# A change to a kernel

A Trainium2 kernel in raw Bass. Each change is traced through the code before it is run; then its result is given, and at the end why.

## The inputs

From the reference program:

~~~python
D_MODEL = 1024
BATCH = 1
SEQ = 256
DEPTH = 2
CHUNK = 64
EPS = 1e-6
GM_WIDTH = 1024
GM_GROUPS = 4
GM_BLOCK = 128
MLA_HEADS = 8
MLA_NOPE = 128
MLA_ROPE = 64
MLA_VDIM = 128
MLA_QK_DIM = MLA_NOPE + MLA_ROPE
MLA_Q_RANK = 384
MLA_KV_RANK = 256
MLA_WIDTH = MLA_HEADS * MLA_VDIM
ROPE_THETA = 10000.0
Q_BLOCK = 128
LRU_WIDTH = 1280
LRU_BLOCKS = 16
LRU_BW = LRU_WIDTH // LRU_BLOCKS
LRU_C = 8.0
CONV_W = 4
IN_SIZES = (GM_WIDTH, GM_WIDTH, GM_WIDTH, MLA_Q_RANK, MLA_KV_RANK, MLA_ROPE, MLA_WIDTH,
            LRU_WIDTH, LRU_WIDTH, D_MODEL, D_MODEL, D_MODEL)
N_IN = sum(IN_SIZES)
N_A = DEPTH // 2
N_B = DEPTH - N_A
POOL_WINDOWS = (2, 4, 8, 16)
POOL_GROUP = D_MODEL // len(POOL_WINDOWS)
N_HEADS = 16
HEAD_DIM = 64
N_KV_GROUPS = 4
HEADS_PER_GROUP = N_HEADS // N_KV_GROUPS
CMP_STRIDE = 16
CMP_LEN = 2 * CMP_STRIDE
CMP_HIDDEN = 128
SLC_BLOCK = 64
N_SELECT = 16
WINDOW = 512
Q_BLOCK_2 = 64
N_BRANCH = 3
ROPE_THETA_2 = 500000.0
ROT_DIM = HEAD_DIM // 4
D_FF = 2816
def setup_inputs(seed=0):
    out = dict(first_inputs(seed))
    for name, value in second_inputs(seed + 1).items():
        if name != "x":
            out[name + "_2"] = value
    return out
def setup_inputs(seed=0):
    import zlib
    import numpy as np
    out = dict(_drawn_inputs(seed))
    spreads = {}
    factors = {'gm_ln_g': 4.464,
     'gm_ln_b': 4.127,
     'gm_bs': 3.979,
     'mla_q_norm_g': 8.0,
     'mla_kv_norm_g': 8.0,
     'lru_b_a': 42.332,
     'lru_b_x': 24.612,
     'norm_kv_2': 8.0,
     'cmp_pos_k_2': 8.0,
     'cmp_pos_v_2': 4.129,
     'ffn_conv_b_2': 4.882,
     'norm_ple_2': 8.0}
    for name, (base, spread) in spreads.items():
        noise = np.random.default_rng([zlib.crc32(name.encode()), seed]).standard_normal(out[name].shape)
        drawn = base * np.exp(spread * noise) if base else spread * noise
        out[name] = __import__('jax').numpy.asarray(drawn.astype(out[name].dtype))
    for name, factor in factors.items():
        out[name] = (out[name] * factor).astype(out[name].dtype)
    return out
~~~

## The kernel

This version passes the check below. Parts that the changes do not touch are left out, as marked.

~~~python
import math
from collections import defaultdict
from contextlib import ExitStack
import numpy as np
import concourse.bass as bass
from concourse import mybir
F32 = mybir.dt.float32
F32R = mybir.dt.float32r
I32 = mybir.dt.int32
ACT = mybir.ActivationFunctionType
ALU = mybir.AluOpType
AX = mybir.AxisListType
P = 128
D = 1024
TOK = 256
TT = TOK // P
KT = D // P
L = 2
EPS = 1e-6
GM = 1024
GM_GROUPS = 4
QR, KVR, ROPE, NOPE, VD, HEADS = 384, 256, 64, 128, 128, 8
QKD = NOPE + ROPE
LRU = 1280
LT = LRU // P
# ... lines 26 to 38 left out
SW = 256
PIECE = 1024
RING = 6
SHIFT = 16
FF = 2816
FT = FF // P
# ... lines 45 to 68 left out
def weight_slots():
    out = []
    for l in range(L):
# ... lines 72 to 75 left out
    for l in range(L):
        out += [(8, 256)] * FT + ([(2, 512)] + [(4, 512)] * 5) * 2 + [(4, 512)] * 4
# ... lines 78 to 80 left out
SLOTS = STEPS = weight_slots()
# ... lines 82 to 85 left out
def place(slot):
    k, n = SLOTS[slot]
    return SHIFT if k in (3, 8) else 0
def halves(k):
    return (0, (k + 1) // 2), ((k + 1) // 2, k)
# ... lines 91 to 97 stand in the diff
NCONST = _at
def shape_constants():
    c = np.zeros((P, NCONST), np.float32)
    def put(name, value):
        c[:, CONST[name][0]:CONST[name][1]] = value
    put("ident", np.eye(P))
    put("ones", 1.0)
    s = np.zeros((P, P))
# ... lines 106 to 108 left out
    put("swap1", s)
    s = np.zeros((P, P))
# ... lines 111 to 113 left out
    put("swap2", s)
    inv = (np.float32(10000.0) ** (-np.arange(0, 64, 2, dtype=np.float32) / np.float32(64))).astype(np.float32)
    ang = (np.arange(TOK, dtype=np.float32)[None, :] * inv[:, None]).astype(np.float32)
    put("cos1", np.tile(np.cos(ang), (4, 1)))
    put("sin1", np.concatenate([-np.sin(ang), np.sin(ang)] * 2))
    q = np.arange(P)[:, None]
# ... lines 120 to 126 stand in the diff
    put("cmo1", np.where(e <= q + P, 0.0, -1e30))
    put("cmo0", np.where(e <= q, 0.0, -1e30))
    put("eps", EPS)
    d = np.arange(P) % 64
    inv2 = (np.float32(500000.0) ** (-np.arange(0, 16, 2, dtype=np.float32) / np.float32(16))).astype(np.float32)
    f = np.zeros((P, 4), np.float32)
    f[:, 0] = np.where(d < 16, inv2[d % 8], 0.0)
    f[:, 1] = np.where(d < 8, -1.0, np.where(d < 16, 1.0, 0.0))
    put("freq", f)
    t = np.arange(TOK)
    pools = []
    for win in (2, 4, 8, 16):
        a = ((t[:, None] <= t[None, :]) & (t[:, None] > t[None, :] - win)) / np.minimum(t[None, :] + 1, win)
        a = (a - np.eye(TOK)).astype(np.float32)
        pools += [a[0:P, 0:TOK], a[P:TOK, P:TOK]]
    return np.concatenate([c] + pools, axis=1)
LAYER_ROWS = (("pre", KT), ("qn", 3), ("kvn", 2), ("cw", CONV1 * LT), ("cb", LT),
              ("ba", LT), ("bx", LT), ("lam", LT))
ROW = {}
# ... lines 146 to 172 left out
    def bank(self, ring, j=0):
# ... lines 174 to 178 left out
def program(nc, slots, ins, out):
    ctx = ExitStack()
    with ctx:
        def sb(name, shape, dt=F32):
            return ctx.enter_context(nc.sbuf_tensor(name, shape, dt))
        def overlay(*plans):
# ... lines 185 to 188 left out
                        t = scope.enter_context(nc.sbuf_tensor(name or f"pad{number}_{len(made)}", shape, dt))
                        made[name or f"pad{number}_{len(made)}"] = t
# ... lines 191 to 196 stand in the diff
        cell = sb("cell", [P, 1])
        sink = sb("sink", [P, 8])
        decay = sb("decay", [P, L, LT])
        dt1 = sb("dt1", [P, 4, L, LT])
# ... lines 201 to 208 stand in the diff
        raw = [landing[f"raw{b}"] for b in range(RING)]
        w_lo = [sb(f"w_lo{b}", [P, PIECE + SHIFT], F32R) for b in range(RING)]
        hf = sb("hf", [P, 2, TOK])
        o = overlay(
            [("R", [P, LT, TOK], F32), ("I", [P, LT, TOK], F32),
             ("cqv", [P, 5, TOK], F32), ("c_hi", [P, 5, TOK], F32R), ("c_lo", [P, 5, TOK], F32R),
# ... lines 215 to 236 stand in the diff
             ("pb", [P, 2], F32), ("kcz", [P, 2, NG, 16], F32), ("posi", [P, TOK], I32), ("kcd", [P, 64], F32)],
            [kb(17), ("ident_r", [P, P], F32R), ("causal_r", [P, P], F32R), ("rtmp", [P, 2, TOK], F32),
             ("om", [P, 2, TT, 256], F32), ("otmp", [P, 2, 256], F32), ("Tc", [P, TT, NH, 16], F32)],
            [kb(28), ("q2", [P, KT, TOK], F32), ("kr2", [P, 4, TOK], F32), ("kz", [P, 2, 4, 2, TOK], F32),
             ("h2_hi", [P, KT, TOK], F32R), ("h2_lo", [P, KT, TOK], F32R), ("gtT", [P, TOK], F32), ("tcT", [P, NG, TOK], F32),
             kb(1), ("w1", [P, 2, 16, P], F32), ("cc", [P, 2 * NG + 1, TOK], F32), ("w2", [P, 2, P], F32), ("ge", [P, 4, 60], F32),
             ("ang", [P, 4, TOK], F32), ("vcz", [P, NG, 256], F32)],
            [kb(56), ("t1T", [P, 4, 4, P], F32), ("t0T", [P, 4, 2, P], F32)],
            [kb(78), ("T1", [P, 2, 4, 2, TOK], F32), ("T0", [P, 2, 4, 2, P], F32)],
            [kb(103), (None, [P, 496], F32), ("TcP", [P, TT, NH, 32], F32)],
        )
        ps = [ctx.enter_context(nc.psum_tensor(f"bank{b}", [P, 512], F32)) for b in range(8)]
        sems = {n: ctx.enter_context(nc.semaphore(n)) for n in (
            [f"raw_full{b}" for b in range(RING)] + ["hi_done", "w_split", "w_begun"]
            + [f"full{b}" for b in range(8)] + [f"free{b}" for b in range(8)]
            + ["const_in", "const_first", "x_in0", "x_in1", "post_in", "final_in", "rows_zero", "rows_in", "rows_first", "rows_pool", "par_ready", "x_part", "sq_part",
# ... lines 253 to 257 left out
               "tanh_ready", "gates_ready", "sqrt_ask", "sqrt_done", "m_f", "m_ready", "gate_ready", "decay_part",
# ... lines 259 to 261 left out
               "o_split", "final_ready", "nsa_zero", "masks_r", "h2_ready", "t_max", "tc_ready", "tc_exp", "tc_done", "o_ready", "pool_in", "pos_set", "ht_hi", "ht_ready"])}
# ... lines 263 to 265 left out
        q, qr, kn, vm, kr, krz, xc, zc = o["q"], o["qr"], o["kn"], o["vm"], o["kr"], o["krz"], o["xc"], o["zc"]
        S1, S0, p0T, p1T, zb, yb_hi, yb_lo = (o[k] for k in ("S1", "S0", "p0T", "p1T", "zb", "yb_hi", "yb_lo"))
        vT, lng, lnb, uz, yc_hi, yc_lo = (o[k] for k in ("vT", "lng", "lnb", "uz", "yc_hi", "yc_lo"))
        rec = o["rec"]
        G, ya_hi, ya_lo, ws, wsT, bs = (o[k] for k in ("G", "ya_hi", "ya_lo", "ws", "wsT", "bs"))
# ... lines 271 to 276 left out
        p_in, pf, p_hi, p_lo, pool_a, pt = (o[k] for k in ("p_in", "pf", "p_hi", "p_lo", "pool_a", "pt"))
        y2_hi, y2_lo, ua, ug, sg = (o[k] for k in ("y2_hi", "y2_lo", "ua", "ug", "sg"))
# ... lines 279 to 283 left out
        ident_r, causal_r, h2_hi, h2_lo, gtT = (o[k] for k in ("ident_r", "causal_r", "h2_hi", "h2_lo", "gtT"))
# ... lines 285 to 288 left out
        def piece_of(slot, half):
            piece = 2 * slot + half
            k0, k1 = halves(SLOTS[slot][0])[half]
            return piece, piece % RING, (k1 - k0) * SLOTS[slot][1]
        def weights(t, slot, b, size=PIECE):
            first = place(slot) if b % 2 == 0 else SHIFT - place(slot)
            return t[b][:, first:first + size]
# ... lines 296 to 298 left out
        def _(sp):
# ... lines 300 to 404 left out
            for t in range(TT):
                for half in range(2):
                    cols = slice(half * 512, (half + 1) * 512)
                    sp.wait_ge(sems["out_ready"], 2 * t + half + 1)
                    sp.dma_start(out[0, t * P:(t + 1) * P, cols], m_t[:, t, cols]).then_inc(sems["stored"], 16)
# ... lines 410 to 424 left out
        def _(pool):
# ... lines 426 to 477 left out
            pool.wait_ge(sems["yc_ready"], LT * L)
# ... lines 479 to 493 left out
            pool.wait_ge(sems["f_ready"], 2 + FT)
# ... lines 495 to 500 left out
            pool.wait_ge(sems["sq_part"], 4 + 8 * L + 16)
            pool.dma_start(final_b[:, :], ins["norm_final_2"].partition_broadcast(P)).then_inc(sems["final_in"], 16)
        @block.tensor
        def _(pe):
# ... lines 505 to 511 left out
            def three(out_, lh, ll, rh, rl, start, stop, begins=False):
                first = pe.matmul(out_, lh, rh, start=start, stop=False)
                if begins:
                    begun(first)
                pe.matmul(out_, lh, rl, start=False, stop=False)
                return pe.matmul(out_, ll, rh, start=False, stop=stop)
            def plain(c0, width=P):
                return lambda t, k, n: t[:, k * n + c0:k * n + c0 + width]
            def features(j, job, cols, act, k0=0, start=True, stop=True, ready=None, tiles=KT,
                         only=(0, 1), last_use=True, width=P):
# ... lines 522 to 524 left out
                banks = [w.bank("J", job + t) for t in range(len(cols))]
# ... lines 526 to 530 left out
                for half, k, ka in parts:
                    if k == ka:
                        b = half_ready(slot, half)
                    if ready:
                        pe.wait_ge(sems[ready], w.value(ready, k0 + k + 1 - tiles))
                    for t, col in enumerate(cols):
# ... lines 537 to 540 left out
                        if k == parts[-1][1] and stop:
                            mm.then_inc(sems[f"full{banks[t]}"], 1)
            def queries(j, job):
                slot = w.n["S"] + j
                for half, n in ((0, 2), (1, 1)):
                    banks = [w.bank("J", job + 2 * half + t) for t in range(n)]
# ... lines 547 to 556 left out
            def tokens(j, job, act, k0=0, start=True, stop=True, ready=None, tiles=KT, only=(0, 1)):
                slot = w.n["S"] + j
                k_tiles, n = SLOTS[slot]
                banks = [w.bank("J", job + t) for t in range(TT)]
                if start and 0 in only:
                    for t, bank in enumerate(banks):
                        pe.wait_ge(free[bank], w.turn("J", job + t))
                for half in only:
                    ka, kb = halves(k_tiles)[half]
                    b = half_ready(slot, half)
                    for k in range(ka, kb):
                        if ready:
                            pe.wait_ge(sems[ready], w.value(ready, k0 + k + 1 - tiles))
                        for t in range(TT):
                            hi, lo = (a[:, k0 + k, t * P:(t + 1) * P] for a in act)
                            cols = slice((k - ka) * n, (k - ka + 1) * n)
                            mm = three(ps[banks[t]][:, 0:n], hi, lo, weights(w_hi, slot, b)[:, cols], weights(w_lo, slot, b)[:, cols],
                                       start and k == 0, stop and k == k_tiles - 1, k == ka and t == 0)
                            if stop and k == k_tiles - 1:
                                mm.then_inc(sems[f"full{banks[t]}"], 1)
            def tokens_in_turn(parts, job, act, between=None):
                for t in range(TT):
                    bank = w.bank("J", job + t)
                    if parts[0][1] == 0:
                        pe.wait_ge(free[bank], w.turn("J", job + t))
                    for j, k0 in parts:
                        if between and (t, j) == (1, parts[1][0]):
                            between()
                        slot = w.n["S"] + j
                        k_tiles, n = SLOTS[slot]
                        for half, (ka, kb) in enumerate(halves(k_tiles)):
                            b = half_ready(slot, half)
                            first_piece = (j, half) == (parts[0][0], 0)
                            for k in range(ka, kb):
                                hi, lo = (a[:, k0 + k, t * P:(t + 1) * P] for a in act)
                                cols = slice((k - ka) * n, (k - ka + 1) * n)
                                mm = three(ps[bank][:, 0:n], hi, lo, weights(w_hi, slot, b)[:, cols], weights(w_lo, slot, b)[:, cols],
                                           k0 + k == 0, (j, k) == (parts[-1][0], k_tiles - 1),
                                           k == ka and first_piece == (t == 0))
                    mm.then_inc(sems[f"full{bank}"], 1)
# ... lines 597 to 643 left out
            def keys_values(j, job, act):
                slot = w.n["S"] + j
                bs_ = [half_ready(slot, half) for half in range(2)]
                hi, lo = ([weights(t, slot, b).rearrange("p (h n) -> p h n", h=4) for b in bs_] for t in (w_hi, w_lo))
                for t in range(4):
                    bank = w.bank("J", job + t)
                    pe.wait_ge(free[bank], w.turn("J", job + t))
                    for k in range(2):
                        mm = three(acc(bank), hi[k][:, t, 0:NOPE], lo[k][:, t, 0:NOPE],
                                   act[0][:, k, :], act[1][:, k, :], k == 0, k == 1)
                    mm.then_inc(sems[f"full{bank}"], 1)
                for t in range(TT):
                    bank = w.bank("J", job + 4 + t)
                    pe.wait_ge(free[bank], w.turn("J", job + 4 + t))
                    for k in range(2):
# ... lines 659 to 665 stand in the diff
            pe.wait_ge(sems["rows_first"], 16 * len(FIRST_ACT))
            pe.wait_ge(sems["rows_pool"], 16 * len(FIRST_POOL))
            transposes([rows[:, 0, :]])
            for l in range(L):
                turn_x(between=16 if l else 0)
                for i in range(5):
                    features(0, 0, TWO, h, ready="h_ready")
# ... lines 673 to 690 left out
                pe.wait_ge(sems["conv_ready"], w.taken("conv_ready", LT))
                pe.wait_ge(sems["gate_in"], w.taken("gate_in", 16 * 2 * len(gate_pieces())))
                for t in range(LT):
# ... lines 694 to 776 left out
                def half_wide(act, between=None):
                    for k in range(2):
                        tokens(k, 0, act, k0=4 * k, start=k == 0, stop=k == 1)
# ... lines 780 to 782 left out
                def spatial(tiles):
                    for t in tiles:
                        b = side()
                        for n in range(TT):
                            mm = pe.matmul(ps[b][:, n * P:(n + 1) * P], vT[:, n, t * P:(t + 1) * P],
                                           wsT[:, t * GM_GROUPS // KT, :], start=True, stop=True)
# ... lines 789 to 795 left out
                wide_square("a", (ya_hi, ya_lo), "y_ready")
                wide_square("gb", h)
                wide_square("b", (yb_hi, yb_lo))
                pe.drain().then_inc(sems["b_used"], w.given("b_used"))
                wide_square("gc", h)
                w.go("yc_ready", LT)
# ... lines 802 to 806 left out
                for n in range(2):
                    for j, (k, tiles) in enumerate(PROJ_C):
                        if n == 1 and j == 2:
                            turn_merged(0)
                        tokens(j, 2 * n, (yc_hi, yc_lo), k0=k, start=j == 0, stop=j == 2,
                               ready=None if n else "yc_ready", tiles=LT)
# ... lines 813 to 828 stand in the diff
                pe.wait_ge(sems["p_ready2"], l + 1)
                bs_ = [half_ready(w.n["S"], half) for half in range(2)]
                for u, (n, t) in enumerate(QUARTERS):
                    bank = w.bank("J", u)
                    pe.wait_ge(free[bank], w.turn("J", u))
                    for k in range(2):
                        hi, lo = (a[:, 2 * l + k, t * P:(t + 1) * P] for a in (p_hi, p_lo))
                        cols = slice(n * 512, (n + 1) * 512)
                        mm = three(ps[bank][:, :], hi, lo, weights(w_hi, w.n["S"], bs_[k])[:, cols], weights(w_lo, w.n["S"], bs_[k])[:, cols],
# ... lines 838 to 841 left out
            for t in range(TT):
                pe.wait_ge(sems["x_part"], 4 * (L - 1) + 2 * t + 2)
                turn_token(t, x)
            turned_all()
            def pooled(g):
# ... lines 847 to 849 left out
                for t in range(TT):
                    for k in range(2):
                        pe.wait_ge(sems["h_ready"], w.value("h_ready", 2 * g + k + 1 - KT))
                        slot = w.n["S"]
                        cols = slice((2 * (g % 2) + k) * SW, (2 * (g % 2) + k + 1) * SW)
                        tok = slice(t * P, (t + 1) * P)
                        mm = three(ps[bank][:, t * SW:(t + 1) * SW], h_hi[:, 2 * g + k, tok], h_lo[:, 2 * g + k, tok],
                                   weights(w_hi, slot, b)[:, cols], weights(w_lo, slot, b)[:, cols], k == 0, k == 1, g % 2 == 0 and t == 0 and k == 0)
# ... lines 858 to 885 left out
            def gate_by_token():
                at = w.n["ht_ready"]
                banks = [w.bank("J", t) for t in range(TT)]
                def piece(half, t):
                    slot = w.n["S"]
                    b = half_ready(slot, half)
                    ka, kb = halves(SLOTS[slot][0])[half]
                    if half == 0:
                        pe.wait_ge(free[banks[t]], w.turn("J", t))
# ... lines 895 to 901 stand in the diff
                turn_tile(1)
                piece(1, 0)
# ... lines 904 to 912 stand in the diff
                    ple_product(1)
                turn_x()
                for i in range(FT // 2):
                    features(0, 0, TWO, h, ready="h_ready")
                    features(1, 2, TWO, h)
                    w.go("S", 2), w.go("J", 4)
                w.go("f_ready", FT)
                for n in range(2):
                    for j, (k, tiles) in enumerate(DOWN[:4] if n else DOWN):
                        tokens(j, 2 * n, (y2_hi, y2_lo), k0=k, start=j == 0, stop=j == 5,
                               ready=None if n else "f_ready", tiles=FT)
                    if n:
                        tokens_in_turn([(4, DOWN[4][0]), (5, DOWN[5][0])], 2, (y2_hi, y2_lo), first_tile)
# ... lines 926 to 929 left out
            k0 = w.n["K"]
            def job(name):
                assert w.n["K"] == k0 + NSA_AT[name], name
# ... lines 933 to 1046 left out
            def project2(groups, order, turn=None):
                for g in groups:
                    pe.wait_ge(sems["o_split"], g + 1)
                    for half in range(2):
# ... lines 1051 to 1053 left out
                        for at, (n, t) in enumerate(order):
                            u = QUARTERS.index((n, t))
                            bank = w.bank("J", u)
                            if k == 0:
# ... lines 1058 to 1064 stand in the diff
            query(0)
            b = job("gates")
            pe.wait_ge(free[gate_job % 4], gate_job // 4 + 2)
# ... lines 1068 to 1077 left out
            pe.wait_ge(sems["masks_r"], 1)
# ... lines 1079 to 1123 left out
        def _(act):
            w = Walk(act, "act")
            def hi(j, half, ahead=2):
                slot = w.n["S"] + j + ahead
                if slot < len(SLOTS):
                    piece, b, size = piece_of(slot, half)
                    act.wait_ge(sems[f"raw_full{b}"], landed(piece))
                    act.copy(weights(w_hi, slot, b, size), weights(raw, slot, b, size)).then_inc(sems["hi_done"], 1)
# ... lines 1132 to 1158 left out
            def root(t):
                act.wait_ge(sems["sq_part"], w.value("sq_part"))
                act.wait_ge(sems["sq_bias"], w.taken("sq_bias"))
                act.activation(st[:, 6 + t:7 + t], st[:, 2 * t + 1:2 * t + 2], ACT.Sqrt, bias=st[:, 4 + t:5 + t],
                               scale=1.0 / D).then_inc(sems["root"], w.given("root"))
            def split_h(gain, keep=None):
                for k in range(KT):
# ... lines 1166 to 1170 left out
                    act.activation(h_hi[:, k, :], ps[b][:, (k // 4) * TOK:(k // 4 + 1) * TOK], ACT.Identity, scale=gain(k))\
                        .then_inc(sems["h_hi_done"], w.given("h_hi_done"))
                w.go("h_ready", KT)
                if keep:
                    keep()
                    act.wait_ge(sems["h_ready"], w.value("h_ready"))
                    for k in range(4):
                        act.activation(m[:, k:k + 5:4, :], ps[w.bank("K", k)][:, :].rearrange("p (a n) -> p a n", a=2),
                                       ACT.Identity).then_inc(free[w.bank("K", k)], 1)
# ... lines 1180 to 1182 left out
            def split_token(t, gain):
                for k in range(KT):
                    b = w.bank("K", k % 2)
                    if k < 2:
                        act.wait_ge(full[b], w.turn("K", k))
# ... lines 1188 to 1194 stand in the diff
            act.wait_ge(sems["rows_zero"], 1)
            for name, n in FIRST_ACT:
                act.dma_start(rows[ROW[name]:ROW[name] + n, 0, :], layer_rows(0, name)).then_inc(sems["rows_first"], 16)
# ... lines 1198 to 1213 left out
            def high_yc(i, tile0):
                t = dyn(i, 1, tile0)
                act.wait_ge(sems["yc_f"], w.taken("yc_f"))
                act.copy(yc_hi[:, t, :], R[:, t, :]).then_inc(sems["yc_hi_done"], w.given("yc_hi_done"))
            for l in range(L):
# ... lines 1219 to 1221 left out
                for i in range(5):
# ... lines 1223 to 1227 left out
                    for n in range(2):
                        hi(0, n)
                        first_of("J", n, xc[:, dyn(i, 2, n), :], ACT.Identity,
                                 bias=par[:, bass.ds(l * P + (i * 2 + (ROW["cb"] + n)), 1)],
                                 scale=par[:, bass.ds(l * P + (i * 2 + (ROW["cw"] + 3 * LT + n)), 1)])
# ... lines 1233 to 1252 left out
                for t in range(LT):
# ... lines 1254 to 1259 left out
                    if t == 4:
                        for k in range(5):
                            act.wait_ge(sems["cq_f"], w.taken("cq_f"))
                            act.copy(c_hi[:, k, :], cqv[:, k, :]).then_inc(sems["c_hi_done"], w.given("c_hi_done"))
# ... lines 1264 to 1269 left out
                    act.activation(R[:, t, :], R[:, t, :], ACT.Tanh,
                                          scale=decay[:, bass.ds(l, 1), t])\
# ... lines 1272 to 1310 left out
                def y_tile(k, t, hi_part):
                    act.wait_ge(free[w.bank("K", k)], w.turn("K", k) + 1)
                    act.copy(hi_part[:, t, :], hf[:, t % 2, :]).then_inc(sems["y_hi_done"], w.given("y_hi_done"))
# ... lines 1314 to 1351 left out
                def high_ya():
                    for t in range(KT):
                        act.wait_ge(sems["y_f"], w.taken("y_f"))
                        act.copy(ya_hi[:, t, :], hf[:, t % 2, :]).then_inc(sems["y_hi_done"], w.given("y_hi_done"))
# ... lines 1356 to 1378 left out
                def high_merged(n):
                    for u in range(2):
# ... lines 1381 to 1387 stand in the diff
                    for j in range(1, 5):
                        act.wait_ge(free[w.bank("J", -j)], w.turn("J", -j) + 1)
# ... lines 1390 to 1405 left out
                for n in range(2):
                    if n == 0:
                        high_merged(1)
                        if l == L - 1:
                            for j in range(L):
                                act.wait_ge(sems["pf_ready"], w.taken("pf_ready"))
                                for f in range(2):
                                    ins_ = act.copy(p_hi[:, 2 * j + f, :], pf[:, 2 * j + f, :])
# ... lines 1414 to 1443 left out
            def ffn(l):
# ... lines 1445 to 1451 left out
                for i in range(FT // 2):
                    for s, (dst, c0) in enumerate(((ua, 0), (ug, FT))):
                        for n in range(2):
                            if s == n == 0:
                                act.wait_ge(sems["f_ready"], w.taken("f_ready", 2))
                            first_of("J", 2 * s + n, dst[:, n, :], ACT.Identity,
                                     bias=col(i * 2 + (conv_row(l, 3) + c0 + n)),
                                     scale=col(i * 2 + (conv_row(l, 2) + c0 + n)))
# ... lines 1460 to 1486 left out
                for n in range(2):
# ... lines 1488 to 1493 left out
                    for t in range(TT):
                        if n == 0:
                            act.wait_ge(sems["inverse"], w.value("root", t - 1))
                        evac("J", 2 * n + t, G_t[:, t, n * 512:(n + 1) * 512], ACT.Sigmoid, width=512,
                             scale=st[:, 10 + t:11 + t])
# ... lines 1499 to 1508 left out
            k0 = w.n["K"]
            def at(name):
                return NSA_AT[name] - (w.n["K"] - k0)
            def second_slot():
# ... lines 1513 to 1519 stand in the diff
                        .then_inc(sems["h_hi_done"], w.given("h_hi_done"))
            for j in range(6):
# ... lines 1522 to 1526 left out
                for n in range(2):
# ... lines 1528 to 1530 left out
                    if j < 2:
                        for g_ in range(2):
                            src = ps[b][64 * g_:64 * g_ + 64, 0:TOK]
                            act.activation(cc[0:64, 5 * j + 2 * n + g_, :], src, ACT.Identity)
                            ins_ = act.activation(cc[64:P, 5 * j + 2 * n + g_, 0:TOK - 1], src[:, 1:TOK], ACT.Identity)
# ... lines 1536 to 1544 left out
                if j == 3:
                    act.wait_ge(sems["gelu_ask"], w.taken("gelu_ask"))
                    act.activation(ge[:, 2:4, :], ge[:, 2:4, :], ACT.Tanh, scale=math.sqrt(2 / math.pi))\
# ... lines 1548 to 1557 left out
            for n in range(4):
                ins_ = act.activation(vcz[32 * n:32 * n + NCMP, :, HD * n:HD * n + HD],
                                      ps[b][0:NCMP, 0:256].rearrange("p (g d) -> p g d", g=NG), ACT.Identity)
# ... lines 1561 to 1563 left out
            def query(i):
                for n in range(2):
                    if i < 2:
                        hi(i, n)
                    evac("J", 2 * i + n, q2[:, 2 * i + n, :], scale=SCALE2)
# ... lines 1569 to 1582 left out
                    evac("K", at(f"X{g}.{n}"), t1T[:, n, :, :].rearrange("p b n -> p (b n)"), width=512)
                evac("K", at(f"X{g}.5"), t0T[:, 2:4, :, :].rearrange("p a b n -> p (a b n)"), width=512)
            def high_o(g):
# ... lines 1586 to 1592 stand in the diff
            preload(ACT.Exp)
            exps2(0)
            exps2(1)
# ... lines 1596 to 1624 left out
        def _(dve):
            w = Walk(dve, "dve")
            def lo(j, half, ahead=2):
                slot = w.n["S"] + j + ahead
                if slot < len(SLOTS):
                    piece, b, size = piece_of(slot, half)
                    dve.wait_ge(sems["hi_done"], piece + 1)
                    dve.tensor_tensor(weights(w_lo, slot, b, size), weights(raw, slot, b, size), weights(w_hi, slot, b, size).bitcast(F32),
                                      ALU.subtract).then_inc(sems["w_split"], 1)
# ... lines 1634 to 1641 left out
            def scaled_x(t):
                inverse(t)
                for half in range(2):
                    cols = slice(half * 512, (half + 1) * 512)
                    dve.tensor_scalar(G_t[:, t, cols], x[:, t, cols], st[:, 8 + t:9 + t], None, ALU.mult)\
# ... lines 1647 to 1651 left out
            def low_h(gain, keep=False, between=None):
                for k in range(KT):
# ... lines 1654 to 1657 left out
                    dve.scalar_tensor_tensor(h_lo[:, k, :], ps[b][:, (k // 4) * TOK:(k // 4 + 1) * TOK], gain(k),
                                             h_hi[:, k, :].bitcast(F32), ALU.mult, ALU.subtract)\
# ... lines 1660 to 1664 left out
                w.go("K", KT // 2)
            def low_token(t, gain):
                for k in range(KT):
# ... lines 1668 to 1674 stand in the diff
                    dve.sem_inc(free[w.bank("K", k)], 1)
                w.go("K", 2)
            def add_x_bank(n, t, u):
# ... lines 1678 to 1699 left out
            def decay_input():
                lam = par[:, 0:2 * P].rearrange("p (l n) -> p l n", l=2)[:, :, ROW["lam"]:ROW["lam"] + LT]
# ... lines 1702 to 1719 left out
            def begin(t):
# ... lines 1721 to 1726 left out
                dve.reciprocal(rec[:, :, :], rec[:, :, :]).then_inc(sems["dve_step"], w.given("dve_step"))
# ... lines 1728 to 1748 left out
            for l in range(L):
# ... lines 1750 to 1786 left out
                dve.drain().then_inc(sems["conv_ready"], LT)
# ... lines 1788 to 1876 left out
                def low_y(t, lo_part, hi_part):
                    dve.wait_ge(sems["y_hi_done"], w.taken("y_hi_done"))
                    dve.tensor_tensor(lo_part[:, t, :], hf[:, t % 2, :], hi_part[:, t, :].bitcast(F32),
                                             ALU.subtract).then_inc(sems["y_ready"], w.given("y_ready"))
# ... lines 1881 to 1922 left out
                dve.memset(wsT[64:P, :, 0:64], 0.0).then_inc(sems["wsT_ready"], w.given("wsT_ready"))
# ... lines 1924 to 1962 left out
                def all_ya():
                    ya_tile(0)
                    for t in range(KT):
                        if t + 1 < KT:
                            ya_tile(t + 1)
                        low_y(t, ya_lo, ya_hi)
# ... lines 1969 to 1984 left out
                def set_merged(n, t):
                    b = w.bank("J", t)
                    cols = slice(n * 512, (n + 1) * 512)
                    dve.wait_ge(full[b], w.turn("J", t))
                    dve.tensor_tensor(m_t[:, t, cols], G_t[:, t, cols], ps[b][:, :], ALU.mult).then_inc(free[b], 1)
                def add_merged(n, t, j=None):
                    j = t if j is None else j
                    b = w.bank("J", j)
                    cols = slice(n * 512, (n + 1) * 512)
                    both = hf[:, :, :].rearrange("p a n -> p (a n)")
                    dve.wait_ge(full[b], w.turn("J", j))
                    dve.tensor_tensor(both, G_t[:, t, cols], ps[b][:, :], ALU.mult).then_inc(free[b], 1)
                    dve.wait_ge(free[b], w.turn("J", j) + 1)
                    return dve.tensor_tensor(m_t[:, t, cols], m_t[:, t, cols], both, ALU.add)
                def low_merged(n):
                    for u in range(2):
# ... lines 2001 to 2008 stand in the diff
                    w.go("K", 2)
                none = lambda n, t: None
# ... lines 2011 to 2032 left out
                if l == L - 1:
                    for n in range(L):
# ... lines 2035 to 2041 left out
                    for n in range(L):
# ... lines 2043 to 2051 left out
                def add_y(n, t):
                    b = w.bank("J", 2 * n + t)
                    dve.wait_ge(free[b], w.turn("J", 2 * n + t) + 1)
                    cols = slice(n * 512, (n + 1) * 512)
# ... lines 2056 to 2080 left out
            def flat(t):
                return t.rearrange("p a n -> p (a n)")
# ... lines 2083 to 2108 left out
            def ffn(l, finish):
# ... lines 2110 to 2116 left out
                for i in range(FT // 2):
# ... lines 2118 to 2136 left out
                    for n in range(2):
                        dve.wait_ge(sems["f_hi_done"], w.taken("f_hi_done"))
                        t = dyn(i, 2, n)
                        dve.tensor_tensor(y2_lo[:, t, :], ua[:, n:n + 1, :], y2_hi[:, t, :].bitcast(F32),
                                                 ALU.subtract).then_inc(sems["f_ready"], w.given("f_ready"))
# ... lines 2142 to 2161 left out
                for n in range(2):
# ... lines 2163 to 2169 left out
                    for t in range(TT):
                        cols = slice(n * 512, (n + 1) * 512)
# ... lines 2172 to 2353 left out
                        .then_inc(sems["o_ready"], w.given("o_ready"))
            def low_o(g):
                ring = score_ring(f"C{g}")
# ... lines 2357 to 2364 stand in the diff
            two_masks = [cst[:, CONST[k][0]:CONST[k][0] + 32].rearrange("p (t k) -> p t k", t=2).unsqueeze(2)
                         .to_broadcast([P, TT, NH, 16]) for k in ("cmo0", "cmp0")]
# ... lines 2367 to 2386 left out
            dve.tensor_tensor(tc32, tc32, cm[:, :].unsqueeze(2).to_broadcast([P, 32, 16]), ALU.subtract)\
# ... lines 2388 to 2426 left out
            def final(t):
                dve.wait_ge(sems["final_in"], 16)
                inverse(t)
                for half in range(2):
                    cols = slice(half * 512, (half + 1) * 512)
# ... lines 2432 to 2453 left out
~~~

## The check

Each version is built for the chip and then run in the instruction-level simulator with its race detector on. The run must end, and the outputs must be finite and agree with the reference within bounds. A version can fail by a data race, a semaphore race, a deadlock, NaN or inf, wrong values, a read of memory that it has not written, or a refusal by the build. The simulator fills memory that was never written with NaN and refuses most reads of bytes that still belong to an earlier tile.

## Change 1, to the kernel above

~~~diff
--- before.py
+++ after.py
@@ -91,7 +91,7 @@
 CONST = {}
 _at = 0
 for _name, _n in (("ident", P), ("eps", 1), ("ones", P), ("swap1", P), ("swap2", P), ("cos1", TOK), ("sin1", TOK),
-                  ("mask1", TOK), ("mask0", P), ("causal1", TOK), ("cmp0", 16), ("cmp1", 16), ("cmo0", 16), ("cmo1", 16),
+                  ("mask1", TOK), ("mask0", P), ("causal1", P), ("cmp0", 16), ("cmp1", 16), ("cmo0", 16), ("cmo1", 16),
                   ("freq", 4)):
     CONST[_name] = (_at, _at + _n)
     _at += _n
@@ -120,7 +120,7 @@
     k = np.arange(TOK)[None, :]
     put("mask1", np.where(k // 64 <= (q + P) // 64, 0.0, -1e30))
     put("mask0", np.where(k[:, :P] // 64 <= q // 64, 0.0, -1e30))
-    put("causal1", np.where(k <= q + P, 0.0, -1e30))
+    put("causal1", np.where(k[:, :P] <= q, 0.0, -1e30))
     e = 16 * np.arange(16)[None, :] + 31
     put("cmp1", (e <= q + P) * 1.0)
     put("cmp0", (e <= q) * 1.0)
@@ -191,6 +191,8 @@
             return made
         def kb(n):
             return (None, [P, 256 * n], F32)
+        def steps(n):
+            return (None, [P, SHIFT * n], F32)
         cst = sb("cst", [P, NCONST])
         par = sb("par", [P, 7 * P])
         st = sb("st", [P, 12])
@@ -201,8 +203,9 @@
         sm = sb("sm", [P, 4, 16])
         ln = sb("ln", [P, 8])
         x = sb("x", [P, TT, D])
-        h_hi = sb("h_hi", [P, KT, TOK], F32R)
-        h_lo = sb("h_lo", [P, KT, TOK], F32R)
+        h_room = [sb(name, [P, KT * TOK + SHIFT], F32R) for name in ("h_hi", "h_lo")]
+        h_hi, h_lo = (t[:, 0:KT * TOK].rearrange("p (k n) -> p k n", n=TOK) for t in h_room)
+        s_hi, s_lo = (t[:, SHIFT:SHIFT + KT * TOK].rearrange("p (k n) -> p k n", n=TOK) for t in h_room)
         m = sb("m", [P, KT, TOK])
         w_hi = [sb(f"w_hi{b}", [P, PIECE + SHIFT], F32R) for b in range(RING)]
         landing = overlay([(f"raw{b}", [P, PIECE + SHIFT], F32) for b in range(RING)])
@@ -215,22 +218,22 @@
              ("wg", [P, 2, 2, len(PAIRS), P], F32), ("kr", [P, TOK], F32), kb(1),
              ("q", [P, HEADS, TOK], F32), ("qr", [P, 4, TOK], F32), ("kn", [P, HEADS, TOK], F32),
              ("vm", [P, TT, HEADS * VD], F32), ("krz", [P, 2, TOK], F32), ("xc", [P, LT, TOK], F32),
-             ("zc", [P, LT, TOK], F32)],
+             steps(2), ("zc", [P, LT, TOK], F32), ("rec", [P, 1, TOK], F32)],
             [kb(20), ("S1", [P, HEADS, TOK], F32), ("S0", [P, HEADS, P], F32), ("p0T", [P, HEADS, P], F32),
              ("p1T", [P, 2, 4, P], F32), ("zb", [P, HEADS, TOK], F32),
-             ("yb_hi", [P, KT, TOK], F32R), ("yb_lo", [P, KT, TOK], F32R),
+             steps(1), ("yb_hi", [P, KT, TOK], F32R), ("yb_lo", [P, KT, TOK], F32R),
              ("vT", [P, TT, GM], F32), ("lng", [P, GM], F32), ("lnb", [P, GM], F32),
-             ("uz", [P, KT, TOK], F32), ("rec", [P, 1, TOK], F32), ("wsT", [P, GM_GROUPS, P], F32),
-             ("bs", [P, GM_GROUPS, P], F32), ("yc_hi", [P, LT, TOK], F32R), ("yc_lo", [P, LT, TOK], F32R)],
-            [kb(20), ("G", [P, KT, TOK], F32), ("ya_hi", [P, KT, TOK], F32R), ("ya_lo", [P, KT, TOK], F32R)],
+             ("uz", [P, KT, TOK], F32), steps(14), ("wsT", [P, GM_GROUPS, P], F32),
+             ("bs", [P, GM_GROUPS, P], F32), ("yc_hi", [P, LT, TOK], F32R), steps(2), ("yc_lo", [P, LT, TOK], F32R)],
+            [kb(20), ("G", [P, KT, TOK], F32), steps(1), ("ya_hi", [P, KT, TOK], F32R), ("ya_lo", [P, KT, TOK], F32R)],
             [kb(20), ("ws", [P, GM_GROUPS, P], F32)],
             [kb(28), ("rows", [P, 7, P], F32)],
             [kb(28), ("pool_a", [P, 4, 3 * P], F32), ("pt", [P, TT, D], F32), ("scale_b", [P, D], F32)],
             [kb(78), ("final_b", [P, D], F32)],
-            [(None, [P, 9, TOK], F32), ("p_hi", [P, L * 2, TOK], F32R), ("p_lo", [P, L * 2, TOK], F32R), kb(3),
-             (None, [P, KT, TOK], F32),
-             ("y2_hi", [P, FT, TOK], F32R), ("y2_lo", [P, FT, TOK], F32R), ("ua", [P, 2, TOK], F32),
-             ("ug", [P, 2, TOK], F32), ("sg", [P, 2, TOK], F32)],
+            [steps(9 * 16 - 1), ("p_hi", [P, L * 2, TOK], F32R), ("p_lo", [P, L * 2, TOK], F32R),
+             steps(1), ("sg", [P, 2, TOK], F32), steps(16), (None, [P, KT, TOK], F32),
+             steps(1), ("y2_hi", [P, FT, TOK], F32R), ("y2_lo", [P, FT, TOK], F32R), ("ua", [P, 2, TOK], F32),
+             ("ug", [P, 2, TOK], F32)],
             [("p_in", [P, L, TT, 256], F32), ("pf", [P, L * 2, TOK], F32)],
             [("cos2", [P, TOK], F32), ("sin2", [P, TOK], F32), ("vsw", [P, TT, 2, 256], F32), ("gt", [P, TT, 48], F32),
              ("nm", [P, 2, 16], F32), ("sums", [P, 2, 16], F32), ("rg", [P, 2, 16], F32), ("cm", [P, 32], F32),
@@ -659,7 +662,7 @@
                         mm = three(ps[bank][:, :], act[0][:, k, t * P:(t + 1) * P], act[1][:, k, t * P:(t + 1) * P],
                                    hi[k][:, :, NOPE:2 * P], lo[k][:, :, NOPE:2 * P], k == 0, k == 1, t == TT - 1)
                     mm.then_inc(sems[f"full{bank}"], 1)
-            h = (h_hi, h_lo)
+            h, s = (h_hi, h_lo), (s_hi, s_lo)
             TWO = [plain(0), plain(P)]
             pe.wait_ge(sems["const_first"], 16)
             busy(0, 24)
@@ -813,16 +816,16 @@
                     w.go("S", 3)
                 w.go("J", 4)
                 w.go("m_ready", KT)
-                tokens(0, 0, h, stop=False, ready="m_ready", only=(0,))
+                tokens(0, 0, s, stop=False, ready="m_ready", only=(0,))
                 turn_merged(1)
                 if l == L - 1:
                     pe.wait_ge(sems["p_in_done"], 16)
                     for n in range(L):
                         transposes([p_in[:, n, t, f * P:(f + 1) * P] for f in range(2) for t in range(TT)])
-                tokens(0, 0, h, stop=False, ready="m_ready", only=(1,))
-                tokens(1, 0, h, k0=4, start=False, ready="m_ready")
+                tokens(0, 0, s, stop=False, ready="m_ready", only=(1,))
+                tokens(1, 0, s, k0=4, start=False, ready="m_ready")
                 w.go("S", 2), w.go("J", 2)
-                tokens_in_turn([(0, 0), (1, 4)], 0, h)
+                tokens_in_turn([(0, 0), (1, 4)], 0, s)
                 w.go("S", 2), w.go("J", 2)
             w.go("f_ready", 2)
             def ple_product(l):
@@ -895,7 +898,7 @@
                     for k in range(ka, kb):
                         pe.wait_ge(sems["ht_ready"], at + KT * t + k + 1)
                         tok, cols = slice(t * P, (t + 1) * P), slice((k - ka) * 512, (k - ka + 1) * 512)
-                        three(ps[banks[t]][:, :], h_hi[:, k, tok], h_lo[:, k, tok], weights(w_hi, slot, b)[:, cols],
+                        three(ps[banks[t]][:, :], s_hi[:, k, tok], s_lo[:, k, tok], weights(w_hi, slot, b)[:, cols],
                               weights(w_lo, slot, b)[:, cols], k == 0, False, k == ka and (half == 0) == (t == 0))
                 piece(0, 0)
                 pe.wait_ge(free[w.bank("J", -1)], w.turn("J", -1) + 1)
@@ -904,9 +907,9 @@
                 piece(0, 1)
                 piece(1, 1)
                 w.go("ht_ready", 2 * KT)
-                tokens(1, 0, h, k0=4, start=False, ready="ht_ready")
+                tokens(1, 0, s, k0=4, start=False, ready="ht_ready")
                 w.go("S", 2)
-                tokens_in_turn([(0, 0), (1, 4)], 2, h)
+                tokens_in_turn([(0, 0), (1, 4)], 2, s)
                 w.go("S", 2), w.go("J", 4)
             def ffn(l):
                 if l:
@@ -1058,7 +1061,7 @@
                                 pe.wait_ge(free[bank], w.turn("J", u))
                             begins = at == 0 and (turn is None or (k == 2 * groups[0]) == (turn == 0))
                             cols = slice(n * 512, (n + 1) * 512)
-                            mm = three(ps[bank][:, :], h_hi[:, k, t * P:(t + 1) * P], h_lo[:, k, t * P:(t + 1) * P],
+                            mm = three(ps[bank][:, :], s_hi[:, k, t * P:(t + 1) * P], s_lo[:, k, t * P:(t + 1) * P],
                                        weights(w_hi, slot, b)[:, cols], weights(w_lo, slot, b)[:, cols], k == 0, k == KT - 1, begins)
                             if k == KT - 1:
                                 mm.then_inc(sems[f"full{bank}"], 1)
@@ -1188,7 +1191,7 @@
                     else:
                         act.wait_ge(sems["ht_ready"], w.value("ht_ready", k - 1))
                     at = (k // 2) * P
-                    act.activation(h_hi[:, k, t * P:(t + 1) * P], ps[b][:, at:at + P], ACT.Identity, scale=gain(k))\
+                    act.activation(s_hi[:, k, t * P:(t + 1) * P], ps[b][:, at:at + P], ACT.Identity, scale=gain(k))\
                         .then_inc(sems["ht_hi"], w.given("ht_hi"))
                 w.go("ht_ready", KT)
                 w.go("K", 2)
@@ -1381,7 +1384,7 @@
                         b = w.bank("K", u)
                         act.wait_ge(full[b], w.turn("K", u))
                         k = 4 * n + 2 * u
-                        act.copy(h_hi[:, k:k + 2, :].rearrange("p a n -> p (a n)"), ps[b][:, :])\
+                        act.copy(s_hi[:, k:k + 2, :].rearrange("p a n -> p (a n)"), ps[b][:, :])\
                             .then_inc(sems["m_hi_done"], w.given("m_hi_done"))
                     w.go("K", 2)
                 def evacuated_all():
@@ -1513,7 +1516,7 @@
                 hi(-1, 0), hi(-1, 1)
             split_h(lambda k: col(ROW2["kv"] + k), keep=second_slot)
             act.copy(ident_r[:, :], c["ident"])
-            act.copy(causal_r[:, :], c["causal1"][:, P:TOK]).then_inc(sems["masks_r"], 1)
+            act.copy(causal_r[:, :], c["causal1"]).then_inc(sems["masks_r"], 1)
             def split_h2(tiles):
                 for t in tiles:
                     act.activation(h2_hi[:, t, :], m[:, t, :], ACT.Identity, scale=col(ROW2["mix"] + KT + t))\
@@ -1586,7 +1589,7 @@
                 ring = score_ring(f"C{g}")
                 b = w.bank(*ring)
                 act.wait_ge(full[b], w.turn(*ring))
-                act.copy(h_hi[:, 2 * g:2 * g + 2, :].rearrange("p a n -> p (a n)"), ps[b][:, :])\
+                act.copy(s_hi[:, 2 * g:2 * g + 2, :].rearrange("p a n -> p (a n)"), ps[b][:, :])\
                     .then_inc(sems["o_hi_done"], w.given("o_hi_done"))
             for i in range(3):
                 query(i)
@@ -1668,7 +1671,7 @@
                     b = w.bank("K", k % 2)
                     at, tok = (k // 2) * P, slice(t * P, (t + 1) * P)
                     dve.wait_ge(sems["ht_hi"], w.taken("ht_hi"))
-                    dve.scalar_tensor_tensor(h_lo[:, k, tok], ps[b][:, at:at + P], gain(k), h_hi[:, k, tok].bitcast(F32),
+                    dve.scalar_tensor_tensor(s_lo[:, k, tok], ps[b][:, at:at + P], gain(k), s_hi[:, k, tok].bitcast(F32),
                                              ALU.mult, ALU.subtract).then_inc(sems["ht_ready"], w.given("ht_ready"))
                 dve.wait_ge(sems["ht_ready"], w.value("ht_ready"))
                 for k in range(2):
@@ -2001,8 +2004,8 @@
                         b = w.bank("K", u)
                         k = 4 * n + 2 * u
                         dve.wait_ge(sems["m_hi_done"], w.taken("m_hi_done"))
-                        dve.tensor_tensor(h_lo[:, k:k + 2, :].rearrange("p a n -> p (a n)"), ps[b][:, :],
-                                          h_hi[:, k:k + 2, :].rearrange("p a n -> p (a n)").bitcast(F32), ALU.subtract)\
+                        dve.tensor_tensor(s_lo[:, k:k + 2, :].rearrange("p a n -> p (a n)"), ps[b][:, :],
+                                          s_hi[:, k:k + 2, :].rearrange("p a n -> p (a n)").bitcast(F32), ALU.subtract)\
                             .then_inc(free[b], 1)
                         dve.wait_ge(free[b], w.turn("K", u) + 1)
                         dve.sem_inc(sems["m_ready"], w.given("m_ready", 2))
@@ -2357,8 +2360,8 @@
                 b = w.bank(*ring)
                 dve.wait_ge(full[b], w.turn(*ring))
                 dve.wait_ge(sems["o_hi_done"], w.taken("o_hi_done"))
-                dve.tensor_tensor(flat(h_lo[:, 2 * g:2 * g + 2, :]), ps[b][:, :],
-                                  flat(h_hi[:, 2 * g:2 * g + 2, :]).bitcast(F32), ALU.subtract)\
+                dve.tensor_tensor(flat(s_lo[:, 2 * g:2 * g + 2, :]), ps[b][:, :],
+                                  flat(s_hi[:, 2 * g:2 * g + 2, :]).bitcast(F32), ALU.subtract)\
                     .then_inc(free[b], 1)
                 dve.wait_ge(free[b], w.turn(*ring) + 1)
                 dve.sem_inc(sems["o_split"], 1)
~~~

### Trace

1. Diff, in order.
- `causal1` narrows from TOK to P columns; its fill becomes `k[:, :P] <= q`.
- `steps(n)` adds pads of 64n bytes.
- `h_hi`/`h_lo` become views of 2064-column rooms, with `s_hi`/`s_lo` 16 columns further on.
- Overlay: pad before `zc`, `rec` moved behind it; pads around `yb`, `wsT`, `yc_lo`, `ya`, `p_hi`, `y2_hi`; `sg` moved.
- PE, ACT and DVE accesses for merged values, token-wise ht and attention output o change from h to s. Semaphores and PSUM banks are unchanged.
- `causal_r` copies all of `c["causal1"]`.

2. Constant. The old columns 128..255 hold k = 128+j, tested `128+j <= q+128`, that is `j <= q`. The new columns hold exactly that. The old first half was all zero. The copy into the [P, P] tile `causal_r` has 128 columns on both sides. `cmp0, cmp1, cmo0, cmo1` remain adjacent, so the 32-column `two_masks` views still hold their pairs. Other readers of `causal1`, if any, are in omitted lines. Closed for the printed use.

3. Space, per partition. `cst`: 128+1+384+512+256+128+128+64+4 = 1605 words, 6420 bytes. `par` 3584, `st` 48, `cell` 4, `sink` 32, `decay` 80, `dt1` 320, `sm` 256, `ln` 32: 10776 so far. `x` 8192, h rooms 2 × 8256 = 16512, `m` 8192: 43672. `w_hi` is 6 × 4160 = 24960, and so are `landing` and `w_lo`. `hf` is 2048.

4. The overlay's plan B: 20+8+4+4+4+8 KiB reaches 48; +64 B gives `yb_hi` 48.0625 to 56.0625, `yb_lo` to 64.0625, `vT` to 72.0625, `lng` to 76.0625, `lnb` to 80.0625, `uz` to 88.0625. Fourteen steps reach 88.9375; `wsT` to 90.9375, `bs` to 92.9375, `yc_hi` to 102.9375, pad to 103.0625, `yc_lo` to 113.0625. Plan A needs `len(PAIRS)`: blocks of 80 in five tiles give 5 diagonal and 8 crossing pairs, 13, so `wg` is 26 KiB. Then `kr` 61, q 63, `qr` 71, `kn` 75, `vm` 83, `krz` 91, `xc` 93 to 103, `zc` 103.125 to 113.125, `rec` to 114.125 KiB. The maximum is 116864 bytes.

5. Adding everything separately gives 43672 + 74880 + 2048 + 116864 = 237464. The old version on this count is 236696, above even 224 KiB, yet it passes. The count must double something: `landing` is an overlay whose scopes can close, and `w_lo` has the same shape and follows it, so `raw` and `w_lo` can share bytes (the split subtracts in place). Without the double count the old version is 211736 and the new one 212504. The Trainium skill's SBUF page leaves about 208 KiB, 212992. Rounding small tiles to 32 bytes adds about 72. It fits with a few hundred bytes left; the overlay's body is omitted, so this reading is inferred.

6. Are the views sound? s ends at 16+2048 = 2064, the room's width. Each s tile is 256 contiguous columns, so merging `k:k+2` with `rearrange` is still one run of 512. A start 64 bytes later is aligned for a 4-byte type. Legal.

7. Does every s read have an s write? Merged: `act.copy(s_hi[:, k:k + 2, :]` and `dve.tensor_tensor(s_lo[...]`, with k = 0,2 for n=0 and 4,6 for n=1; PE reads `tokens(..., s, ready="m_ready")`. Tokens: `split_token` and `low_token` write s, while `piece`, `tokens(1, 0, s` and `tokens_in_turn(..., 2, s)` read it. Output: `high_o`/`low_o` write, `project2` reads. h remains with `split_h`/`low_h`, `features`, `pooled` and `wide_square`, among others. No printed pair is split across names.

8. Does writing s tile k hit a live h tile k+1, whose first 16 columns it covers? For the merge, s tile 3 reaches column 1040, inside h tile 4. The last h reads are `wide_square("gc", h)`; `turn_merged(0)` is issued later on PE, and `high_merged` waits `full[b]` from it. The tensor page states that MATMULs complete in program order, so all h reads are finished. Closed. With n=1, s tiles 4..7 start at column 1040 while PE reads s 0..3, ending at 1040: disjoint.

9. The other way: `split_h` writes h after the transposes of the new x, which PE issues after its last s read. DVE reads of `s_hi` precede its `m_ready`, `ht_ready` or `o_split` increments, which PE waits for. In `high_o(1)` columns 528..1040 are written while group 0's 16..528 may be read: disjoint. Token 0 of tile k is columns 16+256k to 144+256k and token 1 the next 128: disjoint too. For `high_o(0)`, an h read on PE after the C0 product would matter; none is printed, and lines 933 to 1046 are omitted.

10. FFN plan: 143 steps are 9152 bytes; `p_hi` to 13248, `p_lo` to 17344, one step to 17408, `sg` 17 to 19 KiB, then 20, 28, `y2_hi` at 28.0625, `ug` ending at 76.0625. Does `p_hi` hit the small NSA tiles? These sum to 6144+384+512+8+512+1024+256 = 8840 bytes, below 9152 even rounded. `ident_r` at 17408 lies after `p_lo`. `sg` shares bytes with `ident_r`, `causal_r` and `rtmp`, phase against phase; `act.copy(ident_r...)` follows `split_h`, hence the earlier FFN's x. `final_b` at 78 is clear of `ug`.

11. `ya_hi` 28.0625 to 36.0625 now touches `p1T`, and `ya_lo` to 44.0625 touches `zb` tile 4. Both are attention data. `wide_square("a")` is issued before "b", but the `yb` tiles come from the attention; if `zb` heads were read after `all_ya`, even the old overlap with `zb` tiles 0..3 would be delicate. The exact evacuation order is in omitted lines. `yb_lo` tile 6 reaches into q tile 0 and tile 7 into q tile 1, both older heads.

12. `yc_lo` tile t begins 64 bytes below `zc` tile t, so it reaches back into tile t-1 and never forward. `yc_hi` does the same against `xc`. `rec` at 113.125 is beyond `yc_lo` and shares bytes with no other plan.

13. New neighbours: `bs` 90.9375 takes the last 64 bytes of `vm` (token tile 1, head 7), and `yc_hi` tile 0 the last 64 bytes of `krz`. Could `bs` be loaded once `krz` is dead while the last PV still reads `vm`? Could `high_yc` write before the scores finish? `wsT`, `lng` and `uz` already lay over `vm`, `qr` and `kn`, and PE consumes `yc_ready` only after `wide_square("gc")`; R is also kept clear by `kb(20)` in the three later plans that begin with it, which points to a late `yc_hi`. The waits before these writes are in omitted lines, so this does not close fully.

14. Weighing: no fault follows from printed lines. The riskiest new access is an s write over the next h tile, closed by `act.wait_ge(full[b], w.turn("K", u))` after a later PE transpose. Residual risks are a race on `vm`/`bs` or `krz`/`yc_hi`, then the tight space. A pass is the forecast.

Verdict before the run: it passes the check (chance of passing: 70 in 100).

### Result

The version passed the check.

## Why change 1 passed

A near version read memory that it had not written, or went out of bounds:

~~~text
RuntimeError: Attempt to read data for sbuf tensor p_lo (id: 92) accessed memory that's potentially conflicting with
  - ident_r (line 189, 
~~~

From that version to this one:

~~~diff
--- before.py
+++ after.py
@@ -231,6 +231,6 @@
             [kb(28), ("pool_a", [P, 4, 3 * P], F32), ("pt", [P, TT, D], F32), ("scale_b", [P, D], F32)],
             [kb(78), ("final_b", [P, D], F32)],
-            [(None, [P, 9, TOK], F32), steps(1), ("p_hi", [P, L * 2, TOK], F32R), ("p_lo", [P, L * 2, TOK], F32R),
-             ("sg", [P, 2, TOK], F32), steps(15), (None, [P, KT, TOK], F32),
+            [steps(9 * 16 - 1), ("p_hi", [P, L * 2, TOK], F32R), ("p_lo", [P, L * 2, TOK], F32R),
+             steps(1), ("sg", [P, 2, TOK], F32), steps(16), (None, [P, KT, TOK], F32),
              steps(1), ("y2_hi", [P, FT, TOK], F32R), ("y2_lo", [P, FT, TOK], F32R), ("ua", [P, 2, TOK], F32),
              ("ug", [P, 2, TOK], F32)],
~~~

The FFN plan has little room around `p_hi` and `p_lo`. They are filled at `l == L - 1`, and the second layer's tiles are still read by `ple_product(1)`. In between, the second half writes `ident_r` and the small tiles before it.

`steps(9 * 16 - 1)` is one pad of 143 steps of 64 bytes, 9152 bytes. `p_hi` then ends at 13248 and `p_lo` at 17344. `ident_r` starts after `kb(17)`, at 17408, so 64 bytes stay free. The small tiles from `cos2` to `kcd` take 8840 bytes, below 9152. Both sides are clear.

In the near version `(None, [P, 9, TOK], F32), steps(1)` starts `p_hi` at 9280, and `p_lo` runs from 13376 to 17472, 64 bytes into `ident_r`. The message names `p_lo` and `ident_r`. The overlapped bytes are the end of `p_lo` tile 3, which `a[:, 2 * l + k, t * P:(t + 1) * P]` reads at l = 1, k = 1, t = 1; that this is the failing read is likely. The deciding rule is the check's, and the message fits it: most reads of bytes that still belong to another tensor, here those that `ident_r` wrote over after `p_lo`, are refused. The old plan, with 9 KiB in front, ended `p_lo` exactly at 17408.

For the merged values, the views h and s hold because `high_merged` waits `full[b]` of a PE transpose issued after the layer's last h reads. For `split_token` and `high_o` the printed lines do not show the whole order.

On a chip. No chip run of this version is shown, and a pass in the simulator leaves that open.

The trace in hindsight. Step 10 decided it: it put the end of `p_lo` at 17344, `ident_r` at 17408 and the small tiles at 8840 bytes, all correct on recount. It did not say that `p_lo` must outlive the write of `ident_r`, and step 14 ranked another access as riskiest. Steps 4 and 5 rested on a derived `PAIRS` length and an inferred sharing of `raw` and `w_lo`; the pass settles that the space suffices, not that sum. Steps 9, 11 and 13 rested on left-out lines. The pass shows no race found there for `vm` and `bs`, `krz` and `yc_hi`, `zb` and `ya_lo`, or `high_o(0)` in the simulator, without showing which waits order them.

To carry over. When pads shift tensors in overlaid memory plans, add up in bytes both ends of every tensor that must outlive a phase of another plan, and compare them with that plan's neighbours.
